# A change to a kernel

A Trainium2 kernel in Tile. Each change is traced through the code before it is run; then its result is given, and at the end why.

## The inputs

From the reference program:

~~~python
D_MODEL = 1024
BATCH = 1
SEQ = 512
DEPTH = 1
HEAD_DIM = 64
N_DIFF_HEADS = (D_MODEL // 2) // (2 * HEAD_DIM)
N_DIL_HEADS = (D_MODEL // 2) // HEAD_DIM
DIFF_WIDTH = N_DIFF_HEADS * 2 * HEAD_DIM
DIL_WIDTH = N_DIL_HEADS * HEAD_DIM
MIX_WIDTH = DIFF_WIDTH + DIL_WIDTH
D_FF = 256 * ((8 * D_MODEL // 3 + 255) // 256)
DILATED_CONFIGS = ((128, 1), (512, 4), (2048, 16))
NUM_BUCKETS = 32
MAX_DISTANCE = 2048
N_BIAS_COLS = 2 * N_DIFF_HEADS + N_DIL_HEADS
Q_BLOCK = 128
EPS = 1e-6
kernel_name = 'hybrid_diffattn_dilated_macaron'
_drawn_inputs = setup_inputs
def setup_inputs(seed: int = 0) -> dict:
    key = jax.random.key(seed)
    ks = jax.random.split(key, 20)
    f32 = jnp.float32
    nrm = lambda k, shape, scale: jax.random.normal(k, shape, f32) * scale
    gain = lambda k, shape: 1.0 + 0.05 * jax.random.normal(k, shape, f32)
    return {
        'x': jax.random.normal(ks[0], (BATCH, SEQ, D_MODEL), f32),
        'ffn1_norm': gain(ks[1], (DEPTH, D_MODEL)),
        'ffn1_w_gate': nrm(ks[2], (DEPTH, D_MODEL, D_FF), D_MODEL ** -0.5),
        'ffn1_w_up': nrm(ks[3], (DEPTH, D_MODEL, D_FF), D_MODEL ** -0.5),
        'ffn1_w_down': nrm(ks[4], (DEPTH, D_FF, D_MODEL), D_FF ** -0.5),
        'mix_norm': gain(ks[5], (DEPTH, D_MODEL)),
        'w_in': nrm(ks[6], (DEPTH, D_MODEL, 3 * MIX_WIDTH), D_MODEL ** -0.5),
        'lambda_q1': nrm(ks[7], (DEPTH, HEAD_DIM), 0.1),
        'lambda_k1': nrm(ks[8], (DEPTH, HEAD_DIM), 0.1),
        'lambda_q2': nrm(ks[9], (DEPTH, HEAD_DIM), 0.1),
        'lambda_k2': nrm(ks[10], (DEPTH, HEAD_DIM), 0.1),
        'subln_gain': gain(ks[11], (DEPTH, 2 * HEAD_DIM)),
        'w_out': nrm(ks[12], (DEPTH, MIX_WIDTH, D_MODEL), MIX_WIDTH ** -0.5),
        'ffn2_norm': gain(ks[13], (DEPTH, D_MODEL)),
        'ffn2_w_gate': nrm(ks[14], (DEPTH, D_MODEL, D_FF), D_MODEL ** -0.5),
        'ffn2_w_up': nrm(ks[15], (DEPTH, D_MODEL, D_FF), D_MODEL ** -0.5),
        'ffn2_w_down': nrm(ks[16], (DEPTH, D_FF, D_MODEL), D_FF ** -0.5),
        'rel_bias': nrm(ks[17], (NUM_BUCKETS, N_BIAS_COLS), 0.3),
        'final_norm': gain(ks[18], (D_MODEL,)),
    }
def setup_inputs(seed=0):
    import zlib
    import numpy as np
    out = dict(_drawn_inputs(seed))
    spreads = {}
    factors = {'lambda_k1': 25.056,
     'lambda_q2': 27.944,
     'lambda_k2': 42.028,
     'ffn2_norm': 3.125,
     'lambda_q1': 8.0,
     'mix_norm': 3.91}
    for name, (base, spread) in spreads.items():
        noise = np.random.default_rng([zlib.crc32(name.encode()), seed]).standard_normal(out[name].shape)
        drawn = base * np.exp(spread * noise) if base else spread * noise
        out[name] = __import__('jax').numpy.asarray(drawn.astype(out[name].dtype))
    for name, factor in factors.items():
        out[name] = (out[name] * factor).astype(out[name].dtype)
    return out
~~~

## The kernel

This version passes the check below. Parts that the changes do not touch are left out, as marked.

~~~python
import heapq
import math
from contextlib import ExitStack
import numpy as np
import concourse.bacc as _bacc
import concourse.bass as bass
import concourse.tile as _tile
from concourse import mybir
from concourse._compat import with_exitstack
from concourse.bass_utils import run_bass_kernel_spmd as _run
from concourse.masks import make_identity
F32 = mybir.dt.float32
# ... lines 13 to 17 left out
P = 128
S = 512
# ... lines 20 to 24 left out
NQ = S // P
# ... lines 26 to 45 left out
HS = S // 2
# ... lines 47 to 67 left out
def tile_macaron(ctx: ExitStack, tc, xs, xT, wf, wgu1, wst1, wd1, wdg1, wqk, wv, wo, wgu2, wst2, wd2,
                 wdg2, lams, relb, onehot, addc, out):
    nc = tc.nc
    V, A, G, T = nc.vector, nc.scalar, nc.gpsimd, nc.tensor
    ctx.enter_context(tc.manual_schedule(engines={mybir.EngineType.PE}))
    cp = ctx.enter_context(tc.tile_pool(name="cp", bufs=1))
    sl = ctx.enter_context(tc.tile_pool(name="sl", bufs=1))
    tp = ctx.enter_context(tc.tile_pool(name="tp", bufs=2))
    wp = ctx.enter_context(tc.tile_pool(name="wp", bufs=3))
    sp = ctx.enter_context(tc.tile_pool(name="sp", bufs=4))
    pp = ctx.enter_context(tc.tile_pool(name="pp", bufs=4, space=PSUM))
    dp = ctx.enter_context(tc.tile_pool(name="dp", bufs=1, space=DRAM))
    def slot(i, nm, dt=F32):
        return sl.tile([P, S], dt, tag=f"slot{i}", name=nm)
    def mm_bank(nm):
        return pp.tile([P, S], F32, tag="mm", name=nm, bufs=4)
    cp.tile([P, 96], F32, tag="pad", name="pad")
    xh = [cp.tile([P, S], F32R, tag=f"xh{k}", name=f"xh{k}") for k in range(KD)]
    xl = [cp.tile([P, S], F32R, tag=f"xl{k}", name=f"xl{k}") for k in range(KD)]
    sq = cp.tile([P, S], F32, tag="sq", name="sq")
    ones_m = cp.tile([P, P], F32, tag="ones", name="ones_m")
    ident = cp.tile([P, P], F32, tag="ident", name="ident")
    x = [None] + [cp.tile([P, S], F32, tag=f"x{k}", name=f"x{k}")[:] for k in range(1, KD)]
    x0 = sp.tile([P, S + 4 * KD + 1], F32, tag="x0", name="x0", bufs=1)
    sm = x0[:, S:]
    x[0] = x0[:, :S]
    w_all = wp.tile([P, 6 * PLACE], F32R, tag="w", name="w", bufs=1)
# ... lines 95 to 100 left out
        raw = wp.tile([P, 1024], F32, tag="raw", name=f"raw_{nm}")
# ... lines 102 to 107 left out
        raw, h, l = load_w(src, nm, n, shift)
        split_w(raw, h, l, 0, n)
        return h, l
    def mm3(po, wh, wl, mh, ml, first, last, on=False):
        T.matmul(po, wh, mh, start=first, stop=False, skip_group_check=on)
        T.matmul(po, wh, ml, start=False, stop=False, skip_group_check=on)
        T.matmul(po, wl, mh, start=False, stop=last, skip_group_check=on)
    def gain(norm, k):
        return sm[:, norm * KD + k:norm * KD + k + 1]
    def split_x(k, norm, h, l, both=False):
        g = gain(norm, k)
        if both:
            A.activation(h[:, :256], x[k][:, :256], AF.Copy, scale=g)
            V.tensor_scalar_mul(h[:, 256:], x[k][:, 256:], g)
        else:
            A.activation(h[:], x[k], AF.Copy, scale=g)
        V.scalar_tensor_tensor(l[:], x[k], g, h[:].bitcast(F32), op0=ALU.mult, op1=ALU.subtract)
    def early_x(nm):
        return ([slot(28 + k, f"eh{nm}{k}", F32R) for k in range(KD)],
                [slot(36 + k, f"el{nm}{k}", F32R) for k in range(KD)])
    def square_x(k):
        if k == 0:
            A.activation(sq[:], x[k], AF.Square)
        else:
            t = tp.tile([P, S], F32, tag="ob", name=f"sqt{k}")
            A.activation(t[:], x[k], AF.Square)
            G.tensor_tensor(sq[:], sq[:], t[:], op=ALU.add)
    def rsqrt_steps(v, n, nm):
        yi = sp.tile([P, n], I32, tag=f"yi{n}", name=f"yi_{nm}", bufs=2)
        t = sp.tile([P, n], F32, tag=f"yt{n}", name=f"yt_{nm}", bufs=2)
# ... lines 138 to 151 left out
    def rstd(nm, res):
        def means():
            ps = pp.tile([P, S], F32, tag="t" if nm == "n3" else "s", name=f"st_{nm}", bufs=2)
# ... lines 155 to 157 left out
            v = sp.tile([P, NQ], F32, tag="nv", name=f"nv_{nm}", bufs=1)
            V.tensor_scalar_add(v[:], ps[:, :NQ], EPS)
            y = rsqrt_small(v[:], NQ, nm)
            col = res["col"] = sp.tile([P, NQ], F32, tag="rcol", name=f"rcol_{nm}", bufs=1)
            V.tensor_copy(col[:], y)
            dg = res["dg"] = tp.tile([P, S], F32, tag="ptb", name=f"dg_{nm}")
            for i in range(NQ):
                V.tensor_scalar_mul(dg[:, i * P:(i + 1) * P], ident[:], col[:, i:i + 1])
        def spread():
            pb = pp.tile([P, S], F32, tag="s", name=f"bc_{nm}", bufs=2)
            T.matmul(pb[:], ones_m[:], res["dg"][:], start=True, stop=True)
            bc = res["bc"] = cp.tile([P, S], F32, tag="rbc", name=f"rbc_{nm}")
            V.tensor_copy(bc[:], pb[:])
        return means, spread
    def ffn(wgu, wst, wd, wdg, n0, n1, norm, early, res, nm, hooks, ended, first=None,
# ... lines 173 to 176 left out
        def activated(j, t):
            h = ah[j] = slot(j, f"ah{nm}{j}", F32R)
            l = al[j] = slot(JF + j, f"al{nm}{j}", F32R)
# ... lines 180 to 186 left out
        def gate(j, pg, pu):
            t1 = tp.tile([P, S], F32, tag="ptb", name=f"t1{nm}{j}")
            if j < n0:
# ... lines 190 to 192 left out
                t2 = tp.tile([P, S], F32, tag="ob", name=f"t2{nm}{j}")
# ... lines 194 to 199 left out
        def normed_x(p):
            for k in (2 * p, 2 * p + 1):
                n = slot(8 + k, f"nx{nm}{k}")
                nx.append(n)
# ... lines 204 to 207 left out
        def t_places():
            rows = [tp.tile([P, 5 * HS], F32R, tag=f"pr{p % 2}", name=f"tt{nm}{p}")
                    for p in range(4)]
            more = tp.tile([P, 12 * HS], F32R, tag="tx", name=f"tx{nm}", bufs=1)
            tl.extend(t[:, :4 * HS] for t in rows)
            th.extend(more[:, 4 * p * HS:4 * (p + 1) * HS] for p in range(3))
            th.append([t[:, 4 * HS:] for t in rows])
        def t_sums(p, i, q):
# ... lines 216 to 218 left out
            u0, u1 = slice(0, HS), slice(HS, S)
# ... lines 220 to 225 left out
        def t_casts(p, i):
            t = nx[2 * p + i]
            u0, u1 = slice(0, HS), slice(HS, S)
# ... lines 229 to 233 left out
        def t_rests(p, i):
# ... lines 235 to 238 left out
            else:
                for q in range(2):
                    V.tensor_tensor(tl[p][:, i * S + q * HS:i * S + (q + 1) * HS],
                                    t[:, q * HS:(q + 1) * HS],
                                    th[p][2 * i + q].bitcast(F32), op=ALU.subtract)
        left, right = slice(0, HS), slice(HS, S)
# ... lines 245 to 253 left out
        for o in (SEVEN[i] for i in (0, 3, 1, 2, 4, 5, 6)):
            for u in pair:
                begin.setdefault(u, len(ops))
                ops.append((u, o))
                starts.append(now)
                now += STEP
        for u in units[2:]:
            begin[u] = len(ops)
            seven = LAST_SEVEN if last is not None and u == units[-1] else SEVEN
            for o in (("p",),) if u[0] == "p" else seven:
                ops.append((u, o))
                starts.append(now)
                now += PLAIN_STEP if u[0] == "p" else STEP
        starts.append(now)
# ... lines 268 to 281 left out
        def weight_sums(u):
# ... lines 283 to 285 left out
            for i, (a, b) in enumerate(((a21, a22), (a11, a21))):
                t = slot(sum_slots(u)[i], f"s{2 * i + 1}{nm}{'_'.join(map(str, u))}")
                nc.sync.dma_start(t[:], a)
                nc.gpsimd.dma_start(t[:], b, accum_op=ALU.add)
                sums[u].append(t)
        def load_first():
            g[n1] = {r: slot(i, f"g{r}{nm}{n1}") for r, i in enumerate(FIRST_GATES)}
            for u in pair:
                raws[u] = [wp.tile([P, 1024], F32, tag="raw", name=f"raw0{nm}{u[0]}")]
                nc.sync.dma_start(raws[u][0][:], rows(u)[0])
        def load_ends():
            t = wp.tile([P, 1024], F32, tag="raw", name=f"raw1{nm}")
            for i, u in enumerate(pair):
                e = t[:, i * 512:(i + 1) * 512]
                nc.sync.dma_start(e, rows(u)[1][:, 512:])
                raws[u].append(e)
        def load(u):
            raws[u] = []
            whole = [wd[u[1]]] if u[0] == "p" else [rows(u)[0], rows(u)[1][:, 512:]]
            for a in whole:
                t = wp.tile([P, 1024], F32, tag="raw", name=f"raw{len(raws[u])}{nm}{u[0]}")
                nc.sync.dma_start(t[:, :a.shape[-1]], a)
                raws[u].append(t)
# ... lines 309 to 316 left out
        def total(t):
            u, o = ops[t]
            r0 = raws[u][0]
            if o[0] == "s2":
                s2 = second[u] = tp.tile([P, S], F32, tag="ob", name=f"s2{nm}{t}")[:]
# ... lines 322 to 324 left out
        def high(t):
# ... lines 326 to 330 left out
            else:
                if not half:
                    h, l = w_place(ODD)
                    half.extend([(h[:, :512], l[:, :512]), (h[:, 512:], l[:, 512:])])
# ... lines 335 to 341 left out
        def moving(u, block):
# ... lines 343 to 348 left out
            c = slice(i * HS, (i + 1) * HS)
# ... lines 350 to 354 left out
        def put(time, f, *a):
            at(time, 0, f, *a)
# ... lines 357 to 368 left out
        def product(t):
            u, o = ops[t]
            h, l = made.pop(t)
            if o[0] == "p":
                m = u[1]
                po = mm_bank(f"pd{nm}{m}")
                for k in range(PLAIN):
                    c = slice(k * P, (k + 1) * P)
                    mm3(po[:], h[:, c], l[:, c], ah[k][:], al[k][:], k == 0, k == PLAIN - 1)
                put(starts[t + 1], stt, x[m], po[:], 0.5, x[m], ALU.add)
                return
            if t == begin[u]:
                made[u] = {}
                for b, tag in zip("wxyz", bank_tags(u)):
                    made[u][b] = pp.tile([P, S], F32, tag=tag, name=f"p{b}{u[0]}{nm}{t}",
                                         bufs=4 if tag == "mm" else 2)[:, :HS]
# ... lines 385 to 394 left out
            elif o[0] == "s2":
                at(starts[t + 1], -1, A.copy, banks["y"], banks["x"])
            elif u[0] == "d":
# ... lines 398 to 406 left out
        def pair_step(t, u, o, banks):
# ... lines 408 to 410 left out
            def silu(r, c, p, scale=1.0):
                if r not in g.setdefault(j, {}):
                    g[j][r] = tp.tile([P, S], F32, tag="ptb", name=f"g{r}{nm}{j}")
                A.activation(g[j][r][:, c], p, AF.Silu, scale=scale)
            if o == "s3":
                put(t, A.copy, p7, pz)
            elif u[0] == "g":
# ... lines 418 to 422 left out
                elif o == "s1":
                    put(t, add, res["bc"][:, right], py, p7)
                elif o == "a22":
                    put(t, add, p7, px, p7)
                    put(t + 2 * STEP * (j > n1), silu, 1, slice(0, S), res["bc"][:], -1.0)
                elif o == "s4":
                    put(t, silu, 0, right, py)
            else:
# ... lines 431 to 433 left out
                elif o == "s1":
                    put(t, add, sq[:, right], py, p7)
                elif o == "a22":
                    put(t, add, sq[:, left], px, p7)
                    put(t, stt, g1[:], sq[:], -1.0, g1[:], ALU.mult)
                elif o == "s4":
                    put(t, mul, g0[:, right], py, g0[:, right])
                    kept(j, t - STEP, t - 3 * STEP, t)
        def kept(j, t1, t0, t2):
# ... lines 443 to 450 left out
            if j < PLAIN:
                for r, t in ((1, t1), (0, t2)):
                    h = ah[j + r] = slot(j + r, f"ah{nm}{j + r}", F32R)
                    l = al[j + r] = slot(JF + j + r, f"al{nm}{j + r}", F32R)
                    parts(t + STEP, h[:], l[:], g[j][r][:])
                return
            places = [lambda n=n, i=i: slot(i, f"h{n}{nm}{j}", F32R)
# ... lines 458 to 498 left out
        def down_step(t, u, o, banks):
# ... lines 500 to 507 left out
            elif o == "a12":
                put(t, stt, x0_[:, left], pw, 0.5, x0_[:, left], ALU.add)
            elif o == "s1":
                put(t, stt, x1_[:, right], py, -0.5, x1_[:, right], ALU.add)
            elif o == "a22":
# ... lines 513 to 517 left out
            elif group == 1 and o in ("a22", "s4"):
                ended(m + (o == "a22"), t, put)
        def schedule():
            seen = {}
            for t, (u, o) in enumerate(ops):
# ... lines 523 to 526 left out
                else:
# ... lines 528 to 540 left out
                    if o[0] in ("s2", "s4"):
                        if u == pair[1] and o[0] == "s2":
                            at(starts[t] - 5 * STEP, 2.9, total, t)
                        elif t == begin["u", n1 + 2] + 2:
# ... lines 545 to 575 left out
        for j in range(j0, n1):
# ... lines 577 to 583 left out
            if j == 2 and first is not None:
                pg, pu = [pp.tile([P, S], F32, tag="t", name=f"p{c}{nm}2", bufs=2) for c in "gu"]
# ... lines 586 to 606 left out
            due.append((j, pg, pu))
# ... lines 608 to 612 left out
    few = sp.tile([P, 10], F32, tag="few", name="few", bufs=1)
# ... lines 614 to 616 left out
    warm = pp.tile([P, S], F32, tag="s", name="warm", bufs=2)
# ... lines 618 to 624 left out
    with tc.manual_schedule(engines={mybir.EngineType.DVE, mybir.EngineType.Activation}):
        for t in range(4):
            raw = wp.tile([P, 1024], F32, tag="raw", name=f"raw_f{t}")
            h, l = w_place()
            for kk in range(2):
# ... lines 630 to 634 left out
                pieces = [(0, 256), (256, 512)] if k == 0 else [(kk * 512, kk * 512 + 512)]
                for c0, c1 in pieces:
                    nc.sync.dma_start(raw[:, c0:c1], wf[t, :, c0:c1])
                split_x(k, 0, early[0][k], early[1][k], k == 0)
                for c0, c1 in pieces:
# ... lines 640 to 642 left out
                else:
                    sqts[k] = slot(4 + k, f"sqt{k}")
# ... lines 645 to 657 left out
    def bias_load():
        oh = tp.tile([P, 1280], F32, tag="pr0", name="oh")
        ohr = tp.tile([P, 1280], F32R, tag="pr0", name="ohr")
        rb, rbr = oh[:, RL:RL + 32], ohr[:, RL:RL + 16]
        ac = tp.tile([P, 1280], F32, tag="pr1", name="ac")
# ... lines 663 to 667 left out
        bias_in.extend([oh, ohr, rb, rbr, ac])
# ... lines 669 to 678 left out
    def bias_rows():
        oh, ohr, rb, rbr, ac = bias_in
        bv = tp.tile([P, 1280], F32, tag="pr1", name="bv")[:16, :RL]
        for c0 in (0, 320):
            pb = pp.tile([P, S], F32, tag="s", name=f"pbias{c0}", bufs=2)
# ... lines 684 to 688 left out
    def lam_steps():
# ... lines 690 to 692 left out
        ls = sp.tile([P, 2], F32, tag="lme", name="ls", bufs=1)
# ... lines 694 to 707 left out
    def strip(h, i):
        b = slot(8 + i, f"strip{h}")
# ... lines 710 to 716 left out
    def squared(m, t, put, mixer=False):
# ... lines 718 to 720 left out
        sqt = {}
        def square():
            sqt[0] = tp.tile([P, S], F32, tag="ptb", name=f"sqd{m}")
            A.activation(sqt[0][:], x[m], AF.Square)
        put(t + STEP, square)
        late = 2 if not mixer or m > 5 or m == 0 else 2 if m < 4 else 2
        put(t + late * STEP, lambda: V.tensor_tensor(sq[:], sq[:], sqt[0][:], op=ALU.add))
    def to_mixer(m, t, put):
        g = gain(1, m)
        put(t + STEP, lambda: A.activation(xh[m][:], x[m], AF.Copy, scale=g))
        squared(m, t, put, True)
        late = 2 if m > 5 or m < 2 else 2 if m < 4 else 8
        put(t + late * STEP, lambda: V.scalar_tensor_tensor(xl[m][:], x[m], g, xh[m][:].bitcast(F32),
                                                  op0=ALU.mult, op1=ALU.subtract))
    ffn(wgu1, wst1, wd1, wdg1, EARLY[0], PAIRED[0], 0, early, n1, "a", {(2, 3): spread}, to_mixer,
        firsts, (bias_load, bias_parts, bias_rows, lam_steps))
    plan = ["v0", "q0", "q1", "v1", "q2", "q3", "q4", "v2", "q5", "q6", "v3", "q7"]
    v_end = [8 * plan.index(f"v{u // 2}") + 8 for u in range(8)]
    at = {}
    def put(t, rank, f, *a):
        at.setdefault(t, []).append((rank, f, a))
    units, chunks = [], []
    held = {}
    def unit(src, nm, shift=0):
        units.append((src, nm, 1024, shift))
        return len(units) - 1
    loaded, ready, later = {}, {}, []
    def load(n):
        if n < len(units) and n not in loaded:
            loaded[n] = load_w(*units[n])
            ready[n] = loaded[n][1:]
    def high(n, c):
        raw, h, l = loaded[n]
        A.copy(h[:, c:c + 512], raw[:, c:c + 512])
    def low(n, c):
        raw, h, l = loaded[n]
        V.tensor_tensor(l[:, c:c + 512], raw[:, c:c + 512], h[:, c:c + 512].bitcast(F32),
                        op=ALU.subtract)
    def prep(n, now=False):
        if n >= len(units):
            return
        load(n)
        for c in (0, 512):
            if now:
                split_w(*loaded[n], c, c + 512)
            else:
                later.append((lambda c=c: high(n, c), lambda c=c: low(n, c)))
    def ahead(n):
        prep(n + 2)
# ... lines 770 to 776 stand in the diff
    TURN_AT, VALUES_AT, NEXT = (5, 7, 8), (7, 10), 4
    BLOCKS = (((0, 0), (1, 0), (1, 1)), ((2, 0), (3, 0), (2, 1), (3, 1)), ((2, 2), (3, 2), (3, 3)))
    TO = (0, 384, 896)
    def split_v(u, i, po, col, part):
# ... lines 781 to 793 stand in the diff
            A.activation(t[:, :, :HD], a, AF.Copy, scale=col)
        else:
            V.scalar_tensor_tensor(t[:, :, HD:], a, col, t[:, :, :HD].bitcast(F32),
                                   op0=ALU.mult, op1=ALU.subtract)
    def v_chunks(qr):
        vi, hf = qr // 2, qr % 2
        us = [unit(wv[qr, c], f"v{qr}{c}", WIDE) for c in range(2)]
        st = {}
        def chunk(c):
            i, kh = (c % 4, c // 4) if qr == 0 else (c // 2, c % 2)
            if c == 0:
                ahead(us[0])
            if kh == 0:
                st[i] = mm_bank(f"pv{qr}{i}")
            po = st[i][:, :256]
            wh, wl = ready[us[kh]]
            xs = slice(i * P, (i + 1) * P)
            if c == 0:
                T.matmul(po[:, :P], xh[0][:, xs], wh[:, :P], start=True, stop=True)
            for k in range(4 * kh, 4 * kh + 4):
                o = (k % 4) * 256
                T.matmul(po, xh[k][:, xs], wh[:, o:o + 256], start=k == 0, stop=False)
                T.matmul(po, xl[k][:, xs], wh[:, o:o + 256], start=False, stop=False)
                T.matmul(po, xh[k][:, xs], wl[:, o:o + 256], start=False, stop=k == KD - 1)
            if kh == 1:
                col = held["col"][:, i:i + 1]
                if vi == 1:
                    for j in range(2):
                        part = 2 * qr + j, i, po[:, j * P:(j + 1) * P], col
                        split_v(*part, 0)
                        put(8 * plan.index(f"v{qr}") + c + 1, 5.2, split_v, *part, 1)
                else:
                    if hf == 0:
                        vt[vi, i] = slot(vi * 4 + i, f"v{vi}{i}")
                    A.activation(vt[vi, i][:, hf * 256:hf * 256 + 256], po, AF.Copy, scale=col)
            if c == (3 if qr == 0 else 7):
                ahead(us[1])
        return [lambda c=c: chunk(c) for c in range(2 * NQ)]
    qk = {}
    lo, hi = slice(0, 64), slice(64, 128)
    def qk_chunks(u):
        us = [unit(wqk[u, hf], f"qk{u}{hf}") for hf in range(2)]
        st = {}
        def chunk(k):
            if k == 0:
                st["pq"] = mm_bank(f"pq{u}")
                st["pk"] = mm_bank(f"pk{u}")
            wh, wl = ahead(us[k // 4]) if k % 4 == 0 else ready[us[k // 4]]
            for c, pt in ((0, st["pq"]), (1, st["pk"])):
                o = (k % 4) * 256 + c * P
                mm3(pt[:], wh[:, o:o + P], wl[:, o:o + P], xh[k][:], xl[k][:],
                    k == 0, k == KD - 1)
        def tiles():
            b0 = 31 + (u % 2) * 6
            qk[u] = [slot(b0 + i, f"{n}{u}", F32R)
                     for i, n in enumerate(("q0", "q1", "k0", "k1", "l0", "l1"))]
            return qk[u]
        def scaled():
            tq = st["tq"] = slot(28, f"tq{u}")
            tk = st["tk"] = slot(30, f"tk{u}")
            V.scalar_tensor_tensor(tq[:], st["pq"][:], -(HD ** -0.5), held["bc"][:],
                                   op0=ALU.mult, op1=ALU.mult)
            V.tensor_tensor(tk[:], st["pk"][:], held["bc"][:], op=ALU.mult)
            return tq, tk
        def evac_q():
            q0, q1, k0, k1, l0, l1 = tiles()
            tq, tk = scaled()
            A.copy(k0[lo, :], tk[lo, :])
            A.copy(k1[hi, :], tk[hi, :])
            A.copy(q0[lo, :], tq[lo, :])
            A.copy(q1[hi, :], tq[hi, :])
        def evac_k():
            q0, q1, k0, k1, l0, l1 = qk[u]
            tq, tk = st["tq"], st["tk"]
            def other_half(t, a, b):
                nc.sync.dma_start(t[b, :].bitcast(F32), t[a, :].bitcast(F32))
            other_half(k0, lo, hi)
            other_half(k1, hi, lo)
            for a, b, kx, lx in ((lo, hi, k0, l0), (hi, lo, k1, l1)):
                V.tensor_tensor(lx[a, :], tk[a, :], kx[a, :].bitcast(F32), op=ALU.subtract)
                other_half(lx, a, b)
            for a, b, qx in ((lo, hi, q0), (hi, lo, q1)):
                V.tensor_tensor(qx[b, :], tq[a, :], qx[a, :].bitcast(F32), op=ALU.subtract)
        def evac_now():
            q0, q1, k0, k1, l0, l1 = tiles()
            tq, tk = scaled() if u != 7 else (st["tq"], st["tk"])
            for a, b, qx, kx, lx in ((lo, hi, q0, k0, l0), (hi, lo, q1, k1, l1)):
                A.copy(qx[a, :], tq[a, :])
                V.tensor_tensor(qx[b, :], tq[a, :], qx[a, :].bitcast(F32), op=ALU.subtract)
                A.copy(kx[a, :], tk[a, :])
                A.copy(kx[b, :], tk[a, :])
                V.tensor_tensor(lx[a, :], tk[a, :], kx[a, :].bitcast(F32), op=ALU.subtract)
            for a, b, lx in ((lo, hi, l0), (hi, lo, l1)):
# ... lines 887 to 893 stand in the diff
        elif u in SPREAD:
            def send(t, *places):
                for o, a in zip(places, (lo, hi)):
                    for b in (lo, hi):
                        nc.sync.dma_start(o[b, :].bitcast(F32), t[a, :].bitcast(F32))
            def cast_k():
                q0, q1, k0, k1, l0, l1 = tiles()
                t = st["kh"] = slot(0, f"kh{u}", F32R)
                A.copy(t[:], st["tk"][:])
                send(t, k0, k1)
            def low_k():
                q0, q1, k0, k1, l0, l1 = qk[u]
                t = slot(1, f"kl{u}", F32R)
                V.tensor_tensor(t[:], st["tk"][:], st["kh"][:].bitcast(F32), op=ALU.subtract)
                send(t, l0, l1)
            def cast_q(n):
                a = (lo, hi)[n]
                A.copy(qk[u][n][a, :], st["tq"][a, :])
            def low_q(n):
# ... lines 913 to 919 stand in the diff
                put(e + 2 + n, 6.7, cast_q, n)
                put(e + 4 + n, 11, low_q, n)
        else:
            put(e, 11, evac_q)
            put(e + 1, 11, evac_k)
# ... lines 925 to 932 stand in the diff
        n1 = whole["ps"] if p == 3 else t1
        u0, u1 = slice(0, HS), slice(HS, S)
        def less(a, b, c):
            V.tensor_tensor(a, b, c, op=ALU.subtract)
        def negative(a, b, c):
            V.scalar_tensor_tensor(a, b, -1.0, c, op0=ALU.mult, op1=ALU.subtract)
        steps = [lambda: less(t0[:, u0], t0[:, u0], t0[:, u1]),
                 lambda: less(t0[:, u1], n1[:, u1], t0[:, u1]),
                 lambda: negative(t1[:, u1], n1[:, u1], t0[:, u0]),
# ... lines 942 to 962 stand in the diff
            for f in steps:
                f()
            return high, rest
        return steps + [place] + [lambda i=i, f=f: f(i) for f in (high, rest) for i in range(2)]
    def turned(u):
        if u % 2:
            p, steps = u // 2, []
            if p < 3:
                put(TURN[p][0], 12.5, lambda: steps.extend(mixed_t(p)))
                for i, t in enumerate(TURN[p]):
                    put(t, 12.6, lambda i=i: steps[i]())
    def attention(u, s):
        diff = u < 4
        st = {}
        def begin():
            st["b"] = [strip(2 * u + m, (u % 2) * 2 + m) for m in range(2)]
            st["pr"] = [tp.tile([P, 1280], F32, tag=f"pr{m}", name=f"pr{u}{m}") for m in range(2)]
            t = sp.tile([P, 9, NQ], F32, tag="mx", name=f"small{u}", bufs=3)
            for i, n in enumerate(("mx", "ls", "rl")):
                st[n] = t[:, 2 * i:2 * i + 2, :]
            for i, n in enumerate(("cc", "cs", "ss")):
                st[n] = t[:, 6 + i, :]
        def score(m, i):
            q0, q1, k0, k1, l0, l1 = qk[u]
            qs, ks, ls = ((q0, k0, l0), (q1, k1, l1))[m]
            w = (i + 1) * P
            n = max(w, 256)
            ps = pp.tile([P, S], F32, tag="s", name=f"sc{u}{m}{i}", bufs=2)
            qi = slice(i * P, (i + 1) * P)
            T.matmul(ps[:, :n], qs[:, qi], ks[:, :n], start=True, stop=False)
            T.matmul(ps[:, :n], qs[:, qi], ls[:, :n], start=False, stop=True)
            pi = st["pr"][m][:, OFF[i]:OFF[i] + w]
            V.tensor_tensor_reduce(out=pi, in0=ps[:, :w], in1=st["b"][m][:, w - 1::-1],
                                   op0=ALU.add, op1=ALU.min, scale=1.0, scalar=3.0e38,
                                   accum_out=st["mx"][:, m, i:i + 1])
            A.activation(pi, pi, AF.Exp, scale=-1.0, bias=st["mx"][:, m, i:i + 1],
                         accum_out=st["ls"][:, m, i:i + 1])
        def combine(i):
            V.reciprocal(st["rl"][:, :, i:i + 1], st["ls"][:, :, i:i + 1])
            if diff:
                c = st["cc"][:, i:i + 1]
                V.scalar_tensor_tensor(c, st["ls"][:, 0, i:i + 1], nlam[:],
                                       st["rl"][:, 1, i:i + 1], op0=ALU.mult, op1=ALU.mult)
                ri = slice(OFF[i], OFF[i] + (i + 1) * P)
                p0, p1 = st["pr"]
                V.scalar_tensor_tensor(p0[:, ri], p1[:, ri], c, p0[:, ri],
                                       op0=ALU.mult, op1=ALU.add)
        def turn(m, i):
            w = (i + 1) * P
            pt = pp.tile([P, S], F32, tag="t", name=f"pt{u}{m}{i}", bufs=2)
            for k in range(i + 1):
                T.transpose(pt[:, k * P:(k + 1) * P],
                            st["pr"][m][:, OFF[i] + k * P:OFF[i] + (k + 1) * P], ident[:])
            ptb = tp.tile([P, S], F32, tag="ptb", name=f"ptb{u}{m}{i}", bufs=2)
            if (u, m, i) == (6, 1, NQ - 1):
                V.tensor_copy(ptb[:, :w], pt[:, :w])
            else:
                A.copy(ptb[:, :w], pt[:, :w])
            st["ptb", m, i] = ptb
        def values(m, i):
            if "po" not in st:
                st["po"] = mm_bank(f"po{u}")
                st["po3"] = st["po"][:].rearrange("p (i d) -> p i d", i=NQ)
# ... lines 1026 to 1032 stand in the diff
            ob_ = tp.tile([P, S], F32, tag="ob", name=f"ob{u}")
            ob = st["ob"] = ob_[:].rearrange("p (i d) -> p i d", i=NQ)
            if diff:
                V.tensor_scalar_mul(st["cs"][:], st["rl"][:, 0, :], kap[:])
                for i in range(NQ):
                    A.activation(ob[:, i, :], st["po3"][:, i, :], AF.Square,
                                 scale=st["cs"][:, i:i + 1], accum_out=st["ss"][:, i:i + 1])
        def mean():
            f = st["f"] = sp.tile([P, NQ, 1], F32, tag="f", name=f"f{u}", bufs=2)
            f2 = st["f2"] = f[:].rearrange("p i o -> p (i o)")
            ss = st["ss"]
            V.scalar_tensor_tensor(f2, ss[:], kap_top[:], st["cs"][:], op0=ALU.is_le, op1=ALU.mult)
            V.tensor_scalar(ss[:], ss[:], 1.0 / P, kap_eps[:], op0=ALU.mult, op1=ALU.add)
            st["y"], st["rs"] = rsqrt_steps(ss[:], NQ, f"a{u}")
        def scale(a=0, b=NQ):
            po3, ob = st["po3"][:, a:b], st["ob"][:, a:b]
            if diff:
                V.tensor_tensor(st["f2"], st["f2"], st["y"], op=ALU.mult)
                V.tensor_tensor(ob, po3, st["f"][:, a:b].to_broadcast([P, b - a, P]), op=ALU.mult)
            else:
                for m in range(2):
                    r = st["rl"][:, m, a:b].rearrange("p (i o) -> p i o", o=1)
                    V.tensor_tensor(ob[:, :, m * HD:(m + 1) * HD],
                                    po3[:, :, m * HD:(m + 1) * HD],
                                    r.to_broadcast([P, b - a, HD]), op=ALU.mult)
        def finish():
            ot = pp.tile([P, S], F32, tag="t", name=f"ot{u}", bufs=2)
            for i in range(NQ):
                T.transpose(ot[:, i * P:(i + 1) * P], st["ob"][:, i, :], ident[:])
            h = mh[u] = slot(12 + 2 * u, f"mh{u}", F32R)
            l = ml[u] = slot(13 + 2 * u, f"ml{u}", F32R)
            if diff:
                A.activation(h[:], ot[:], AF.Copy, scale=sub8[:])
            else:
                A.copy(h[:], ot[:])
            st["ot"] = ot
        def finish_whole():
            w = whole[u] = slot(WHOLE[u], f"mx{u}")
            if u == 7:
                whole["ps"] = st["ot"]
                return
            if u == 5:
                A.copy(w[:], st["ot"][:])
                return
            nc.gpsimd.dma_start(w[:], mh[u][:].bitcast(F32))
            nc.gpsimd.dma_start(w[:], ml[u][:].bitcast(F32), accum_op=ALU.add)
        def finish_low():
            h, l, ot = mh[u], ml[u], st["ot"]
            if diff:
# ... lines 1082 to 1085 left out
        def divide(m, i):
# ... lines 1087 to 1091 left out
            else:
                A.activation(pi, pi, AF.Copy, scale=r)
        def turn_parts(m, n):
            if "tx" not in st:
                st["tx"] = tp.tile([P, 12 * HS], F32R, tag="tx", name=f"tx{u}", bufs=1)
            pt = pp.tile([P, S], F32, tag="t", name=f"pt{u}{m}{n}", bufs=2)
# ... lines 1098 to 1102 left out
            h, l = [st["tx"][:, a + TO[n]:a + TO[n] + w] for a in (0, 1280)]
# ... lines 1104 to 1108 left out
        def values_parts(m, hh):
            if hh == 0:
                st["po", m] = mm_bank(f"po{u}{m}")
            last = 2 * hh + 1
            for k in range(last + 1):
                c = P if k == last else 0
                w = vt[u, k // 2][:, k % 2 * 256 + m * P:k % 2 * 256 + m * P + P]
                for q in range(2):
                    o = q * 1280 + TO[hh] + k * 256
                    T.matmul(st["po", m][:, hh * 256 + c:hh * 256 + 256], w,
                             st["tx"][:, o:o + 256 - c],
                             start=k == q == 0, stop=k == last and q == 1, skip_group_check=True)
        def join(m):
            if m == 0:
                whole[u] = slot(WHOLE[u], f"mx{u}")
            t = tp.tile([P, S], F32, tag="ob", name=f"lo{u}{m}")
            po = st["po", m]
            A.copy(t[lo, :], po[hi, :])
            V.tensor_tensor(whole[u][(lo, hi)[m], :], po[lo, :], t[lo, :], op=ALU.add)
        def joined_high():
            h = mh[u] = slot(12 + 2 * u, f"mh{u}", F32R)
            A.copy(h[:], whole[u][:])
        def joined_low():
            l = ml[u] = slot(13 + 2 * u, f"ml{u}", F32R)
# ... lines 1133 to 1135 left out
        if u in STACKED:
# ... lines 1137 to 1152 left out
        tv = max(s + (2 if quick else 5 if diff else 4), v_end[u])
        for i in range(NQ):
# ... lines 1155 to 1157 left out
            if diff:
# ... lines 1159 to 1166 left out
        if diff:
# ... lines 1168 to 1171 left out
        if quick:
            put(e - 1, 13, scale, 0, NQ - 1)
            put(e, 9, scale, NQ - 1, NQ)
        else:
            put(e, 7, scale)
# ... lines 1177 to 1187 left out
    WO = 3
# ... lines 1189 to 1213 left out
    with tc.manual_schedule(engines={mybir.EngineType.PE, mybir.EngineType.DVE,
                                     mybir.EngineType.Activation}):
        lows = []
        for t in range(max(len(chunks), max(at) + 1)):
# ... lines 1218 to 1228 left out
            if later:
                hi_, lo_ = later.pop(0)
                hi_()
                lows.append(lo_)
# ... lines 1233 to 1236 left out
    for i, m in enumerate((WO + 1, WO + 3)):
        a11, a12, a21, a22 = [wo[m + j // 2][:, j % 2 * 512:j % 2 * 512 + 512] for j in range(4)]
        for j, n, parts in ((0, "s3", (a11, a21)), (1, "s2", (a21, a22, a11)),
                            (2, "s1", (a21, a22)), (3, "s4", (a21, a22, a11, a12))):
            t = sums[m, n] = slot((32, 8)[i] + j, f"{n}wo{m}")
# ... lines 1242 to 1247 left out
    def put(t, f, *a):
        count[0] += 1
        evs.append((t, count[0], f, a))
    def load_pair(m):
        raws[m] = []
        for a in (wo[m], wo[m + 1][:, 512:]):
            t = wp.tile([P, 1024], F32, tag="raw", name=f"raw_wo{m}_{len(raws[m])}")
            nc.sync.dma_start(t[:, :a.shape[-1]], a)
            raws[m].append(t)
# ... lines 1257 to 1261 left out
    def piece_high(t):
        if not half:
            h, l = w_place(ODD)
            half.extend([(h[:, :512], l[:, :512]), (h[:, 512:], l[:, 512:])])
# ... lines 1266 to 1270 left out
    def product(t):
        m, (o, bank, block) = seq[t]
        h, l = made.pop(t)
        if o == "a11":
            tags = ("t", "s", "s", "t") if m == WO + 1 else ("mm",) * 4
            banks[m] = {n: pp.tile([P, S], F32, tag=g, name=f"pv{n}wo{m}",
                                   bufs=4 if g == "mm" else 2)[:, :HS]
                        for n, g in zip("wxyz", tags)}
        if t == 0:
            T.matmul(banks[m]["w"][:, :P], h[:, :P], mixed[0]["b11"][0][:, :P],
                     start=True, stop=False, skip_group_check=True)
        seeded = o not in ("a11", "s3")
        for p in range(4):
            c = slice(p * P, (p + 1) * P)
            mm3(banks[m][bank], h[:, c], l[:, c], *mixed[p][block], not seeded and p == 0, p == 3,
                seeded)
    def settle(t):
        m, (o, bank, _) = seq[t]
        ps = banks[m][bank]
        left, right = slice(0, HS), slice(HS, S)
        p7 = held["bc"][:, left]
        def add(k, c, f, a):
            V.scalar_tensor_tensor(x[k][:, c], a, f, x[k][:, c], op0=ALU.mult, op1=ALU.add)
        if o == "a11":
            A.copy(banks[m]["x"], ps)
        elif o == "s3":
            A.copy(p7, ps)
            add(m + 1, left, -1.0, p7)
            add(m + 1, right, -1.0, p7)
        elif o == "s2":
            A.copy(banks[m]["y"], ps)
        elif o == "a12":
            add(m, left, 1.0, ps)
        elif o == "s1":
            add(m + 1, right, -1.0, ps)
        elif o == "a22":
            add(m + 1, left, -1.0, ps)
        else:
            add(m, right, 1.0, ps)
    def early_high(k):
        A.activation(early[0][k][:], x[k], AF.Copy, scale=gain(2, k))
    def early_low(k):
        V.scalar_tensor_tensor(early[1][k][:], x[k], gain(2, k), early[0][k][:].bitcast(F32),
                               op0=ALU.mult, op1=ALU.subtract)
    def add_mixed(m):
        V.tensor_tensor(x[m], wo_ps[m][:], x[m], op=ALU.add)
    def third():
        wo_ps[WO] = mm_bank(f"pwo{WO}")
        wo_mm(WO, range(KD))
    def square(k):
        if k == 0:
            A.activation(sq[:], x[k], AF.Square)
        else:
            sqt[k] = (slot(3 + k, f"sqt{k}") if k < 5 else
                      tp.tile([P, S], F32, tag="ptb" if k == 7 else "ob", name=f"sqt{k}"))
            A.activation(sqt[k][:], x[k], AF.Square)
    def add_square(k):
        V.tensor_tensor(sq[:], sq[:], sqt[k][:], op=ALU.add)
    wo3, last_t, sqt = wo_units[WO], [], {}
    load(wo3)
    load_pair(WO + 1)
    for m in range(WO):
        wo_mm(m, [KD - 1])
    put(-1.3, high, wo3, 0)
    put(-1.2, low, wo3, 0)
    put(-1.1, lambda: last_t.extend(mixed_t(3)))
    put(-0.65, piece_high, 0)
    put(-0.1, high, wo3, 512)
    put(-0.05, low, wo3, 512)
    put(0, piece_high, 1)
    put(0, third)
    put(0.1, piece_low, 0)
    put(0.5, piece_high, 2)
    put(0.6, piece_low, 1)
    put(1.0, piece_high, 3)
    put(1.1, lambda: last_t[0](0))
    put(1.2, lambda: last_t[0](1))
    put(1.3, piece_low, 2)
    put(1.4, lambda: last_t[1](0))
    put(1.5, lambda: last_t[1](1))
    put(2.1, piece_low, 3)
    for k, t, h, r, e, q in ((0, 3.5, 4.1, 4.7, 6.0, 0), (1, 4.2, 5.1, 7.2, 6.2, 9.3),
                             (2, 4.6, 6.6, 8.6, 16.5, 10.0), (3, 7.0, 9.7, 10.3, 16.6, 16.7)):
        put(t, add_mixed, k)
        put(h, early_high, k)
        put(r, square, k)
        put(e, early_low, k)
        if k:
            put(q, add_square, k)
    def early_raw(hf):
        raw = early_w[0, hf] = wp.tile([P, 1024], F32, tag="raw", name=f"raw_gub0_{hf}")
        nc.sync.dma_start(raw[:], wgu2[0, hf])
    def early_weights(hf, t):
        w = early_w[0, hf] = (early_w[0, hf], *w_place())
        for c in (0, 512):
            put(t + c / 900, A.copy, w[1][:, c:c + 512], w[0][:, c:c + 512])
            put(t + 2 + c / 900, V.tensor_tensor, w[2][:, c:c + 512], w[0][:, c:c + 512],
                w[1][:, c:c + 512].bitcast(F32), ALU.subtract)
    put(8.0, load_pair, WO + 3)
    for hf, t, u in ((0, 14.0, 19.2), (1, 17.0, 22.5)):
        put(t, early_raw, hf)
        put(u, early_weights, hf, u)
    start = [5.19 + 1.31 * i for i in range(len(seq) + 1)]
    for i, (m, (o, _, _)) in enumerate(seq):
        if i > 3:
            t = max(start[i // 2 * 2 - 4] if i > 5 else 5.2, start[i] - 4.1)
            put(t + 0.5 * (i % 2), piece_high, i)
            put(t + 0.7 + 0.5 * (i % 2), piece_low, i)
        put(start[i], product, i)
        put(start[i + 1] - 0.02, settle, i)
        if o in ("a22", "s4"):
            k, t = m + (o == "a22"), start[i + 1]
            put(t + 1.6, early_high, k)
            put(t + 2.2, square, k)
            put({5: 21.7, 4: 22.3, 7: 25.2, 6: 26}[k], early_low, k)
            put({5: 22.9, 4: 23.6, 7: 26.1, 6: 26.5}[k], add_square, k)
    with tc.manual_schedule(engines={mybir.EngineType.DVE, mybir.EngineType.Activation}):
        while evs:
# ... lines 1389 to 1395 stand in the diff
    def last(t, o, put):
        left, right = slice(0, HS), slice(HS, S)
        if o == "s3":
            fin["sq"] = [slot(4 + i, f"sql{i}") for i in range(2)]
        q6, q7 = fin["sq"]
        for name, n, q, c in (("a12", KD - 2, q6, left), ("a22", KD - 1, q7, left),
                              ("s1", KD - 1, q7, right), ("s4", KD - 2, q6, right)):
            if o == name:
                put(t, A.activation, q[:, c], x[n][:, c], AF.Square)
        if o == "s3":
            put(t, A.activation, root[:], eps[:], AF.Sqrt)
        elif o == "s1":
            put(t, final_means, 0)
        elif o == "s4":
            put(t, final_end)
    def final_means(hh):
        ps = pp.tile([P, S], F32, tag="mm", name=f"st_n4{hh}", bufs=4)
        n = NQ // 2
        for i in range(n):
            c = slice((hh * n + i) * P, (hh * n + i + 1) * P)
            for q, src in enumerate((sq, *fin["sq"])):
                T.matmul(ps[:, i:i + 1], src[:, c], ones_d[:, 0:1], start=q == 0, stop=q == 2)
        y = sp.tile([P, n], F32, tag="yt4", name=f"ly{hh}", bufs=2)
        t = sp.tile([P, n], F32, tag="mx", name=f"lt{hh}", bufs=3)
        A.activation(y[:], ps[:, :n], AF.Sqrt, bias=eps[:])
        V.reciprocal(y[:], y[:])
        V.scalar_tensor_tensor(t[:], y[:], -0.5, y[:], op0=ALU.mult, op1=ALU.mult)
        V.scalar_tensor_tensor(t[:], ps[:, :n], EPS, t[:], op0=ALU.add, op1=ALU.mult)
        V.scalar_tensor_tensor(y[:], t[:], 1.5, y[:], op0=ALU.add, op1=ALU.mult)
        dg = fin["dg", hh] = tp.tile([P, S], F32, tag="ptb", name=f"dgl{hh}")
        for i in range(n):
            V.tensor_scalar_mul(dg[:, i * P:(i + 1) * P], ident[:], y[:, i:i + 1])
    def final_spread(hh):
        pb = fin["pb", hh] = pp.tile([P, S], F32, tag="mm", name=f"bcl{hh}", bufs=4)
        T.matmul(pb[:, :HS], ones_m[:], fin["dg", hh][:, :HS], start=True, stop=True)
    def final_out(hh, pairs):
        c = slice(hh * HS, (hh + 1) * HS)
        pb = fin["pb", hh]
        for g2 in pairs:
            y = cp.tile([P, S], F32, tag=f"xh{hh * 4 + g2}", name=f"y{hh}{g2}")
            y2 = y[:].rearrange("p (m q) -> p m q", m=2)
            for j in range(2):
                m = 2 * g2 + j
                V.scalar_tensor_tensor(y2[:, j, :], x[m][:, c], sm[:, 3 * KD + m:3 * KD + m + 1],
                                       pb[:, :HS], op0=ALU.mult, op1=ALU.mult)
                if hh == 1 and g2 == KD // 2 - 1:
                    nc.sync.dma_start(out[m * P:(m + 1) * P, c], y2[:, j, :])
# ... lines 1443 to 1458 left out
_OUT_SHAPE = [D, S]
# ... lines 1460 to 1477 left out
def kernel(x, ffn1_norm, ffn1_w_gate, ffn1_w_up, ffn1_w_down, mix_norm, w_in,
# ... lines 1479 to 1537 left out
    args = [nc.dram_tensor(n + "_dram", arrays[n].shape, mybir.dt.from_np(arrays[n].dtype),
                           kind="ExternalInput").ap() for n in _INS]
    args.append(nc.dram_tensor("out_0_dram", _OUT_SHAPE, F32, kind="ExternalOutput").ap())
# ... lines 1541 to 1544 left out
~~~

## The check

Each version is built for the chip and then run in the instruction-level simulator with its race detector on. The run must end, and the outputs must be finite and agree with the reference within bounds. A version can fail by a data race, a semaphore race, a deadlock, NaN or inf, wrong values, a read of memory that it has not written, or a refusal by the build. The simulator fills memory that was never written with NaN and refuses most reads of bytes that still belong to an earlier tile. Tile gives a tile its slot at its first write; tiles of one tag take their slots in the order in which the code first writes them, while other ready work may be reordered; a deadlock over slots is found when the kernel is built.

## Change 1, to the kernel above

~~~diff
--- before.py
+++ after.py
@@ -770,7 +770,7 @@
         load(n + 3)
         return ready[n]
     vt = {}
-    STACKED = (4, 5)
+    STACKED = (4, 5, 6)
     SPREAD = (5, 6)
     SOONER = (2, 3)
     DIVS = ((1, 1, 1, 1), (1, 1, 1, 1))
@@ -781,13 +781,12 @@
         if u not in STACKED:
             if part:
                 return
-            if (u, i // 2) not in vt:
-                vt[6, i // 2] = vt[7, i // 2] = slot(4 + i // 2, f"v3{i}")
-            o = i % 2 * 256 + (u - 6) * P
-            A.activation(vt[u, i // 2][:, o:o + P], po, AF.Copy, scale=col)
+            if i == 0:
+                vt[u] = slot(2, f"v{u}")
+            A.activation(vt[u][:, i * P:(i + 1) * P], po, AF.Copy, scale=col)
             return
         if i % 2 == part == 0:
-            vt[u, i // 2] = slot(2 * u - 4 + i // 2, f"v{u}{i}", F32R)
+            vt[u, i // 2] = slot((4, 6, 4)[u - 4] + i // 2, f"v{u}{i}", F32R)
         t = vt[u, i // 2][:, i % 2 * 256:i % 2 * 256 + 256].rearrange("p (m c) -> p m c", m=2)
         a = po.rearrange("p (m c) -> p m c", m=2)
         if part == 0:
@@ -887,7 +886,7 @@
                 A.copy(lx[b, :], lx[a, :].bitcast(F32))
         e = 8 * plan.index(f"q{u}") + 7
         if u == 7:
-            put(e, 11, scaled)
+            put(e, 10.1 if u == 7 else 11, scaled)
             put(e + 1, 2.5, evac_now)
         elif u in DIRECT:
             put(e, 11, evac_now)
@@ -913,7 +912,7 @@
                 a, b = ((lo, hi), (hi, lo))[n]
                 V.tensor_tensor(qk[u][n][b, :], st["tq"][a, :], qk[u][n][a, :].bitcast(F32),
                                 op=ALU.subtract)
-            put(e, 11, scaled)
+            put(e, 10.1 if u == 7 else 11, scaled)
             put(e + 1, 6.7, cast_k)
             put(e + 2, 7, low_k)
             for n in range(2):
@@ -925,8 +924,8 @@
         return [lambda k=k: chunk(k) for k in range(KD)]
     mh, ml, whole, mixed = [None] * KD, [None] * KD, {}, [None] * 4
     WHOLE = (29, 43, 24, 25, 26, 27, 29, 43)
-    TURN = ((83, 84, 85, 86, 87, 87, 88, 88, 89), (88, 89, 90, 91, 92, 92, 93, 93, 94),
-            (93, 93, 94, 94, 95, 95, 95, 102, 102))
+    TURN = ((83, 84, 85, 86, 87, 87, 88, 88, 93), (88, 89, 90, 91, 96, 96, 97, 97, 98),
+            (96, 96, 97, 97, 98, 99, 100, 102, 103))
     def mixed_t(p):
         o = []
         t0, t1 = whole[2 * p], whole[2 * p + 1]
@@ -942,21 +941,24 @@
                  lambda: negative(t1[:, u0], t1[:, u1], n1[:, u0])]
         def place():
             if p == 0:
-                o.extend(slot(i, f"tm{i}", F32R)[:] for i in range(4))
-            elif p == 1:
-                t = tp.tile([P, 12 * HS], F32R, tag="tx", name="txm", bufs=1)
-                o.extend(t[:, i * S:(i + 1) * S] for i in range(4))
-            else:
-                o.extend(cp.tile([P, S], F32R, tag=f"{n}{2 * p - 4 + i}", name=f"tm{n}{p}{i}")[:]
+                o.extend(slot(i, f"tm{i}", F32R)[:] for i in (0, 1, 3))
+            else:
+                o.extend(cp.tile([P, S], F32R, tag=f"{n}{(4, 0, 2)[p - 1] + i}", name=f"tm{n}{p}{i}")[:]
                          for n in ("xh", "xl") for i in range(2))
             b = mixed[p] = {"b11": (mh[2 * p][:, u0], ml[2 * p][:, u0])}
             for n, u in (("b21", u0), ("b22", u1)):
                 b[n] = mh[2 * p + 1][:, u], ml[2 * p + 1][:, u]
+            if p:
+                pieces()
+        def pieces():
             for n, i, u in (("t1", 0, u0), ("t3", 0, u1), ("t4", 1, u0), ("t2", 1, u1)):
-                b[n] = o[i][:, u], o[2 + i][:, u]
+                mixed[p][n] = o[i][:, u], o[2 + i][:, u]
         def high(i):
             A.copy(o[i], (t0, t1)[i][:])
         def rest(i):
+            if p == 0 and i == 1:
+                o.append(slot(6, "tm6", F32R)[:])
+                pieces()
             V.tensor_tensor(o[2 + i], (t0, t1)[i][:], o[i].bitcast(F32), op=ALU.subtract)
         if p == 3:
             place()
@@ -1026,7 +1028,7 @@
             d0, dn = (0, P) if diff else (m * HD, HD)
             fo = (u % 4) * P
             for k in range(i + 1):
-                vk = vt[0, k][:, fo + d0:fo + d0 + dn] if diff else vt[u, k // 2][:, k % 2 * 256 + (u - 6) * P + d0:k % 2 * 256 + (u - 6) * P + d0 + dn]
+                vk = vt[0, k][:, fo + d0:fo + d0 + dn] if diff else vt[u][:, k * P + d0:k * P + d0 + dn]
                 T.matmul(st["po3"][:, i, d0:d0 + dn], st["ptb", m, i][:, k * P:(k + 1) * P], vk,
                          start=k == 0, stop=k == i)
         def squares():
@@ -1389,7 +1391,7 @@
             e = min(evs, key=lambda e: e[:2])
             evs.remove(e)
             e[2](*e[3])
-    for i in range(4):
+    for i in range(6):
         xh[i], xl[i] = [cp.tile([P, S], F32R, tag=f"{n}{i}", name=f"{n}b{i}") for n in ("xh", "xl")]
     G.memset(eps[:], EPS)
     fin = {}
~~~

### Trace

1. The hunks, in order.
 - `STACKED = (4, 5, 6)`: unit 6 moves to the parts path (`values_parts`, `join`, tag "tx", two "mm" banks).
 - `split_v`: `vt[7]` becomes one tile in slot 2. `vt[6, i // 2]` becomes F32R in slots 4 and 5 through `(4, 6, 4)[u - 4] + i // 2`.
 - `scaled` in the two `put(e, ...)` lines: rank 10.1 when `u == 7`.
 - `TURN`: later times for the pieces of p = 0, 1, 2.
 - `mixed_t`: p = 0 takes slots 0, 1, 3 and later slot 6. The other p take xh/xl tags from `(4, 0, 2)[p - 1]`. A new `pieces` fills t1 to t4.
 - `values`: unit 7 reads `vt[7][:, k * P + d0 ...]`.
 - `range(6)`: xh/xl 0 to 5 are made anew before the second ffn.

2. `split_v` by hand. v3 has plan index 10, so its chunks run at t = 80 to 87. `kh == 1` holds at c = 1, 3, 5, 7 with i = 0, 1, 2, 3.
 For u = 6 and i = 0, part 0 makes slot 4. At i = 1 the same tile takes columns 256 to 511; i = 2 makes slot 5. `A.activation(t[:, :, :HD], ...)` writes the high halves. Part 1, put at 80 + c + 1, writes the low halves on V from the same PSUM columns.
 `values_parts` reads `vt[u, k // 2][:, k % 2 * 256 + m * P ...]`, the same layout. Slots 4 and 5 were already taken at this moment by the earlier unit 6/7 values, so unit 4's tiles have the same deadline.

3. Unit 7. At i = 0, `slot(2, "v7")` is made, and i = 0 to 3 fill columns 0:128, 128:256, 256:384 and 384:512. The read is `k * P + d0` with `d0 = m * HD` and `dn = HD`, so k = 3, m = 1 ends at 512. All bytes are written before the read.
 Slot 2 previously held v0's i = 2, read by units 0 to 3. Unit starts are on left-out lines; q3's projection ends at t = 47, long before 81, and nothing printed puts unit 3 late. `place` for p = 0 no longer uses slot 2, so v7 can live on.

4. The rank change. In the `u in SPREAD` branch u is 5 or 6, so its conditional always gives 11 and changes nothing. For u = 7, `e` is 95 and `evac_now` comes at 96 using `st["tq"]`. `scaled` still follows the chunk at 95 that ends pq7 and pk7, as far as the rank against the chunk is printed. No fault is visible.

5. `mixed_t(0)` by hand. The step list has four subtractions, `place`, high 0, high 1, rest 0 and rest 1: nine entries for the nine times 83, 84, 85, 86, 87, 87, 88, 88, 93.
 At 87 `o` is [tm0, tm1, tm3]. rest 0 writes `o[2]` = tm3. At 93 rest 1 appends tm6 and writes `o[3]`. The index agrees, and `pieces` then gives t1 and t3 as (o[0], o[2]), and t4 and t2 as (o[1], o[3]).
 So tm6, in slot 6, is the low part of both "t4" and "t2" of `mixed[0]`. Before it slot 6 held `vt[5, 0]`; unit 5's end is on left-out lines, so that hand-over is not settled here.

6. p = 1, 2, 3. p = 1 takes xh4, xh5, xl4, xl5 with high at 96. The q7 chunks run at 88 to 95, and k = 4, 5 at 92 and 93, so those inputs have been read. This frees "tx", which unit 6 now needs. p = 2 uses 0 and 1; p = 3 uses 2 and 3, as before. No two collide.
 whole[6] in slot 29 needs whole[0], last read by rest 0 at 88. Slot 43 is last read by rest 1 at 93. Neither meets a printed conflict.

7. Who else takes slot 6 after t = 93? In the output projection, `square(k)` has `slot(3 + k, f"sqt{k}") if k < 5`. That gives k = 1: slot 4, k = 2: slot 5, k = 3: slot 6, k = 4: slot 7.
 Slots 4 and 5 hold unit 6's values, which are finished before `mh[6]` can feed the projection. Slot 6 now holds tm6. Is tm6 dead when sqt3 is first written?

8. Times. The tuple `(3, 7.0, 9.7, 10.3, 16.6, 16.7)` puts `square(3)` at 10.3. The readers of tm6 are the products: `mm3(banks[m][bank], h[:, c], l[:, c], *mixed[p][block], ...)` with p = 0 and block "t4" or "t2".
 `seq` itself is left out, but its m takes WO + 1 = 4 and WO + 3 = 6 in `product`. Seven operations (a11, s3, s2, a12, s1, a22, s4) face seven blocks (b11, b21, b22, t1 to t4), so each group has use for t4 and t2.

9. When does the m = 6 group run? Its raw weights come from `put(8.0, load_pair, WO + 3)`, so its first `piece_high` cannot precede 8.0. Pieces are put at about `max(start[i // 2 * 2 - 4], start[i] - 4.1)`.
 With start = 5.19 + 1.31 i: i = 4 gives 5.2 plus 0, i = 5 gives 7.64 plus 0.5 = 8.14, and i = 6 gives 8.95. The first m = 6 product is thus at i = 5 or later, at 11.74 or later. Every m = 6 read of tm6 comes after 10.3.

10. Does the order bind? PE is under `tc.manual_schedule` for the whole kernel, and the `while evs:` loop runs under manual scheduling for DVE and Activation. The ACT write of sqt3 therefore stands ahead of every ACT instruction put later.
 The "sl" pool has bufs = 1, so sqt3 gets slot 6 only after tm6 is released, which needs all tm6's readers.
 Those readers include m = 6 products, whose `h` comes from `piece_high`. For i = 6 that is put at 8.95, but i = 8 has max(10.43, 11.57) = 11.57, and later ones come later still. Those casts follow `square(3)` on ACT, by analogy with the other high casts (`A.copy`); the body of `piece_high` is left out.

11. Does the cycle survive if those casts are on DVE? The products also need `settle`: s2 has `A.copy(banks[m]["y"], ps)` and a11 has `A.copy(banks[m]["x"], ps)`, put at `start[i + 1] - 0.02`. For m = 6 these are after 10.3 on ACT, and PE accumulates onto those seeded banks.
 So ACT waits at `square(3)` for PE reads of tm6 that need later ACT work. Before the change slot 6 held unit 5's dead values at 10.3, so the wait was trivial. The new holder closes a circle.

12. `range(6)`: new tiles get a slot only at first write, and the final `y` tiles use the xh tags later. No fault is shown there.

13. Ranking: the slot 6 circle is fixed by program order, not by timing, and the build finds a deadlock over slots before anything runs. The v7 and tm6 arrivals in slots 2 and 6 rest partly on left-out starts, but they rank below it. The forecast is a deadlock: `square(3)` wants slot 6 while tm6 still has readers queued behind it.

Verdict before the run: it deadlocks (chance of passing: 6 in 100).

### Result

The version deadlocked.

~~~text
DeadlockException: Deadlock detected!
Tile sqt3_6708 (needed by I-6709, InstActivation from kernel.py::1328) is waiting for a slot of tag 'slot6' of pool 'sl' (bufs=1); all of that tag's slots are held by tm6_6195.
Tile raw_gub0_1_6816 (needed by I-6817, InstDMACopy from kernel.py::1364) is waiting for a slot of tag 'raw' of pool 'wp' (bufs=3); all of that tag's slots are held by raw_gub0_0_6754, raw_wo6_0_6682, raw_wo6_1_6684.
If the tiles on a line above must be live at the same time, raise bufs= for their tag or give some of them another tag.
  line 1543, in kernel: with _tile.TileContext(nc) as tc:
~~~

## Trying a fix

Steps 7 to 11 found this: sqt3_6708 waits on slot6 for tm6_6195. The raw_gub0_1_6816 line likely follows, because raw_wo6_0_6682 and raw_wo6_1_6684 await blocked casts. sqt3 needs a dead holder's slot: slot 2, left by v7; sqt4's slot 7 avoids tm6.

~~~diff
--- before.py
+++ after.py
@@ -1324,5 +1324,5 @@
             A.activation(sq[:], x[k], AF.Square)
         else:
-            sqt[k] = (slot(3 + k, f"sqt{k}") if k < 5 else
+            sqt[k] = (slot(2 if k == 3 else 3 + k, f"sqt{k}") if k < 5 else
                       tp.tile([P, S], F32, tag="ptb" if k == 7 else "ob", name=f"sqt{k}"))
             A.activation(sqt[k][:], x[k], AF.Square)
~~~

Unit 7's values, the last use of v7, precede the projection that needs mh[7], so square(3) no longer waits for later work. Before the change slot 2 held tm2 through the projection, so no other tile is likely to claim it there; slot numbers add no space. The remaining risk is a second fault behind the deadlock: tm6 keeping slot 6 longer, or unit 6's path on left-out lines. A pass is likely. Chance of passing: 83 in 100.

The patched version passed the check.

The run confirms that moving sqt3 off slot 6 removes the deadlock; the patched version was not run on a chip. The patch cures the fault: `square(3)` now waits for v7's readers. No part of the change is given up. The tag "ptb", which already takes sqt7, is likely another home. The patch leaves the tag 'raw' as it was, so the pass also shows that the 'raw' line followed from the slot 6 wait. That blocked casts are the link stays likely, because the bodies of `piece_high` and `piece_low` are left out. No run tested each hunk alone.

## Why change 1 failed

A tile's first write waits until its tag has a free slot, which the message states for 'slot6' with `bufs=1`. On a manually ordered engine that write also holds back everything placed after it on that engine. Before the change, p = 0's pieces used slots 0 to 3, so no operand of the output projection stood in the slot that `square(3)` takes.

On a chip. The build stops while the instructions are being ordered, so no program exists and nothing reaches a chip.

The trace in hindsight. Steps 7 to 11 decided it. Step 9 has a false number: for i = 4, `max(5.2, start[i] - 4.1)` is max(5.2, 6.33) = 6.33, not 5.2. It is still below 8.0, so the first m = 6 product is still at i = 5 or later.

Step 10's casts and the order of `seq` rested on left-out lines; step 11's settles are printed. The passing result settles, for the check, the open doubts about v7 in slot 2, tm6's arrival in slot 6 and the `TURN` times, as the patched version keeps all three.

To carry over. When a tile is moved into a tag or lives longer there, list every later user of that tag and check whether freeing a slot for it needs work that must come after that user's first write, as work placed behind it on a manually ordered engine must.
